# A change to a kernel

A Trainium2 kernel in Tile. Each change is traced through the code before it is run; then its result is given, and at the end why.

## The inputs

From the reference program:

~~~python
D_MODEL = 1024
BATCH = 1
SEQ = 512
DEPTH = 2
CHUNK = 64
Q_BLOCK = 128
PLE_DIM = 256
RMS_EPS = 1e-6
SB_HEADS = 8
SB_HEAD_DIM = 64
SB_WIDTH = SB_HEADS * SB_HEAD_DIM
DA_HEADS = 4
DA_HEAD_DIM = 64
DA_V_DIM = 2 * DA_HEAD_DIM
DA_QK_WIDTH = DA_HEADS * 2 * DA_HEAD_DIM
DA_WIDTH = DA_HEADS * DA_V_DIM
ROPE_THETA = 500000.0
ROPE_DIM = DA_HEAD_DIM // 4
N_GROUPS = 4
EXPERTS_PER_GROUP = 8
N_EXPERTS = N_GROUPS * EXPERTS_PER_GROUP
TOP_K = 2
EXPERT_HIDDEN = 256
MOE_BLOCK = 256
IN_SIZES = (SB_WIDTH, SB_WIDTH, SB_WIDTH, DA_QK_WIDTH, DA_QK_WIDTH, DA_WIDTH, D_MODEL, D_MODEL)
IN_WIDTH = sum(IN_SIZES)
IN_OFFSETS = tuple(int(o) for o in np.cumsum(IN_SIZES)[:-1])
DEPTH_2 = 1
EPS = 1e-6
D_FF = 2816
MLA_HEADS = 8
MLA_Q_RANK = 384
MLA_KV_RANK = 256
MLA_NOPE = 64
MLA_ROPE = 32
MLA_V = 64
MLA_THETA = 10000.0
MLA_WIDTH = MLA_HEADS * MLA_V
DIL_HEADS = 8
DIL_HEAD_DIM = 64
DIL_PATTERNS = ((128, 1), (512, 4), (2048, 16))
DIL_WIDTH = DIL_HEADS * DIL_HEAD_DIM
def setup_inputs(seed=0):
    out = dict(first_inputs(seed))
    for name, value in second_inputs(seed + 1).items():
        if name != "x":
            out[name + "_2"] = value
    return out
def setup_inputs(seed=0):
    import zlib
    import numpy as np
    out = dict(_drawn_inputs(seed))
    spreads = {}
    factors = {'b_router_group': 3.806, 'g_ple': 4.359, 'q_norm_g_2': 6.069, 'ffn2_post_g_2': 3.583}
    for name, (base, spread) in spreads.items():
        noise = np.random.default_rng([zlib.crc32(name.encode()), seed]).standard_normal(out[name].shape)
        drawn = base * np.exp(spread * noise) if base else spread * noise
        out[name] = __import__('jax').numpy.asarray(drawn.astype(out[name].dtype))
    for name, factor in factors.items():
        out[name] = (out[name] * factor).astype(out[name].dtype)
    return out
~~~

## The kernel

This version passes the check below. Parts that the changes do not touch are left out, as marked.

~~~python
import math
from contextlib import ExitStack
from itertools import chain
import ml_dtypes
import numpy as np
import concourse.bass as bass
from concourse import mybir
F = mybir.dt.float32
R = mybir.dt.float32r
BF = mybir.dt.bfloat16
I32 = mybir.dt.int32
U32 = mybir.dt.uint32
AF = mybir.ActivationFunctionType
ALU = mybir.AluOpType
AX = mybir.AxisListType
S = 512
NT = 4
D = 1024
KT = 8
DEPTH = 2
EPS = 1e-6
NE = 32
CAP = 64
ROUNDS = S // CAP
NRAW, NMORE = 3, 5
NSPLIT = 2
# ... lines 27 to 33 stand in the diff
    return (1.0 / (np.float32(theta) ** (np.arange(half, dtype=np.float32) / np.float32(half)))).astype(np.float32)
INV1 = (np.float32(500000.0) ** (-np.arange(0, 16, 2, dtype=np.float32) / np.float32(16))).astype(np.float32)
INV2 = _inv(500000.0, 8)
INVM = _inv(10000.0, 16)
def _cols(v):
    return np.ascontiguousarray(v.reshape(-1, 128).T)
def _stat(w, kt):
    m = w.shape[1] // 128
    return w.reshape(kt, 128, m, 128).transpose(2, 1, 0, 3).reshape(m, 128, kt * 128)
def _mov(w, kt):
    n = w.shape[1]
    return w.reshape(kt, 128, n).transpose(1, 0, 2).reshape(128, kt * n)
def _pair(a, b):
    return np.concatenate([a, b], axis=-1)
def constants():
# ... lines 49 to 51 left out
    k = np.concatenate([z(p == q), z(swap), z(p % 64 == q[:, :64]), np.broadcast_to(z(1 + np.arange(CAP)[None]), (128, CAP))], axis=1)
    tri = np.concatenate([-z(p >= q), z(p < q)], axis=1)
    r = np.arange(128)
    rot = r % 64 < 16
    cst = np.stack([np.where(rot, INV1[r % 8], 0), np.where(rot, INV2[r % 8], 0), rot * np.where(r % 16 < 8, -1.0, 1.0),
                    rot, ~rot, INVM[r % 16], np.where(r % 32 < 16, -1.0, 1.0)], axis=1)
# ... lines 58 to 60 left out
    tiles = lambda a: a.reshape(NT, 128, S).transpose(1, 0, 2)
# ... lines 62 to 64 left out
def layouts(i):
# ... lines 66 to 71 left out
    vec, at = [], {}
    def col(name, v):
        c = _cols(v)
        at[name] = (sum(x.shape[1] for x in vec), c.shape[1])
        vec.append(c)
# ... lines 77 to 89 left out
    wi, br, wo, pg, pw, wr, ex = [], [], [], [], [], [], []
    two = lambda t: t.reshape(-1, 2, 128, t.shape[2]).transpose(0, 2, 1, 3).reshape(-1, 128, 2 * t.shape[2])
    for l in range(DEPTH):
# ... lines 93 to 109 left out
        gu = np.concatenate([i["w_exp_gate"][l].reshape(NE, KT, 128, 256), i["w_exp_up"][l].reshape(NE, KT, 128, 256)],
                            axis=3).transpose(0, 2, 1, 3).reshape(NE, 128, 4096)
        dn = i["w_exp_down"][l].reshape(NE, 2, 128, 1024).transpose(0, 2, 1, 3).reshape(NE, 128, 2048)
        ex.append(np.concatenate([gu, dn], axis=2).reshape(NE, 128, 3, 2048).transpose(0, 2, 1, 3))
# ... lines 114 to 132 left out
    o["m_ukv"] = f(np.concatenate([_stat(i[n + "_2"][0], 2).transpose(1, 0, 2).reshape(128, 1024) for n in ("w_uk", "w_uv")],
                                  axis=1))
# ... lines 135 to 140 left out
    live = [[g, n, 0] for g, n in parts]
# ... lines 142 to 148 left out
        self.pool, self.bufs = pool, bufs
    def tile(self, shape, dt, tag, name, bufs=1):
        return self.pool.tile(shape, dt, tag=tag, name=name, bufs=self.bufs.get(tag, bufs))
class Ahead:
    def __init__(self, b, gain=None, back=None):
        self.b, self.gain, self.back = b, gain, back
        self.xs, self.t = [], 0
    def tile(self, x, square=True, quick=False):
        b, nc, t = self.b, self.b.nc, self.t
        if self.gain is not None:
            g = b.g(self.gain)[:, t:t + 1]
            hi, lo = b.pair()
            if quick:
                nc.vector.tensor_scalar(hi, x, g, None, op0=ALU.mult)
            else:
                nc.scalar.activation(hi, x, AF.Copy, scale=g)
            nc.vector.scalar_tensor_tensor(lo, x, g, hi.bitcast(F), op0=ALU.mult, op1=ALU.subtract)
            self.xs.append((hi, lo))
        if self.back is not None:
            nc.sync.dma_start(self.back[:, t], x)
        self.t += 1
        if square:
            self.square(t, x)
    def square(self, t, x):
        b, nc = self.b, self.b.nc
        if t == 0:
            self.sum = b.kp.tile([128, S], F, tag="ssq", name=b.name("ssq"), bufs=1)
            nc.scalar.activation(self.sum, x, AF.Square)
        else:
            sq = b.kp.tile([128, S], F, tag="ta", name=b.name("sq"), bufs=2)
            nc.scalar.activation(sq, x, AF.Square)
            if t == KT - 1:
                self.sums = [self.sum, sq]
            else:
                nc.vector.tensor_add(self.sum, self.sum, sq)
    def rstd(self, **kw):
        return self.b.rstd(self.sums, D, **kw)
# ... lines 186 to 190 left out
    def tile(self, x, square=True, quick=False):
        self.b.nc.sync.dma_start(self.out[:, self.t], x)
        self.t += 1
class Build:
    def __init__(self, tc, I, at, taps=None):
        self.tc, self.nc, self.I, self.at, self.taps = tc, tc.nc, I, at, taps
        self.ctx = ExitStack()
        self.uid = 0
        self.cp = self.ctx.enter_context(tc.tile_pool(name="const", bufs=1))
        self.pp = self.ctx.enter_context(tc.tile_pool(name="psum", bufs=1, space=bass.MemoryType.PSUM))
        self.used = [0] * 8
        self.banks(acc=2, s=3, t=3)
        self.dp = self.ctx.enter_context(tc.tile_pool(name="dram", bufs=1, space=bass.MemoryType.DRAM))
        self.xp = self.ctx.enter_context(tc.tile_pool(name="acts", bufs=1))
        self.wp = self.ctx.enter_context(tc.tile_pool(name="weights", bufs=1))
        self.kp = self.ctx.enter_context(tc.tile_pool(name="work", bufs=1))
        self.more, self.turn = None, 0
        self.wide = False
        self.behind = None
        self.first, self.pieces = None, {}
        self.set_users, self.set_load = [], None
    def name(self, s):
        self.uid += 1
        return f"{s}_{self.uid}"
    def table(self, which):
        ins = self.nc.scalar.preload_act_table_set(which)
        for i in self.set_users:
            self.order(ins, i)
        if self.set_load is not None and not self.set_users:
            self.order(ins, self.set_load)
        self.set_users, self.set_load = [], ins
    def order(self, later, earlier):
        self.tc.add_manual_dep(later.ins, earlier.ins.name,
                               mybir.DependencyInfo(mybir.DependencyClass.NoSync, mybir.DependencyReason.DATA),
                               reason="table sets")
    def act(self, out, in_, func, **kw):
        ins = self.nc.scalar.activation(out, in_, func, **kw)
        self.order(ins, self.set_load)
        self.set_users.append(ins)
        return ins
# ... lines 231 to 233 left out
    def pool(self, ctx, name, side="left", **bufs):
        return Pool(ctx.enter_context(self.tc.tile_pool(name=self.name(name), bufs=1, side=side, reuse_waits="tile")), bufs)
    def xtile(self, name="x"):
        return self.xp.tile([128, S], F, tag="x", name=self.name(name), bufs=KT)
    def pair(self, name="xs"):
        return (self.xp.tile([128, S], R, tag="xh", name=self.name(name + "h"), bufs=KT),
                self.xp.tile([128, S], R, tag="xl", name=self.name(name + "l"), bufs=KT))
    def banks(self, **n):
        banks = iter(range(8))
        self.rings = {tag: [next(banks) for _ in range(k)] for tag, k in n.items()}
        self.rings.setdefault("t", self.rings["s"])
        self.rings["wide"] = self.rings["acc"] + self.rings["s"]
    def acc(self):
        return self.ps("wide" if self.wide else "acc")
    def ps(self, tag):
        bank = min(self.rings[tag], key=lambda i: self.used[i])
        self.used[bank] = max(self.used) + 1
        return self.pp.tile([128, 512], F, tag=f"bank{bank}", name=self.name(tag), bufs=1)
    def load(self, ap, ring=None):
# ... lines 253 to 270 stand in the diff
        src = raw[:, c0:c0 + n]
        self.nc.scalar.copy(hi[:, :n], src)
        (lo_eng or self.nc.vector).tensor_sub(lo[:, :n], src, hi[:, :n].bitcast(F))
# ... lines 274 to 276 left out
    def parts(self, src, hi, lo, hi_eng=None, lo_eng=None):
        if (hi_eng or self.nc.scalar) is self.nc.scalar:
            self.nc.scalar.copy(hi, src)
        else:
            hi_eng.tensor_copy(hi, src)
        (lo_eng or self.nc.vector).tensor_sub(lo, src, hi.bitcast(F))
    def mm3(self, out, wh, wl, xh, xl, first, last):
        mm = self.nc.tensor.matmul
        mm(out, wh, xh, start=first, stop=False)
        mm(out, wh, xl, start=False, stop=False)
        mm(out, wl, xh, start=False, stop=last)
    def constants(self):
        nc, cp = self.nc, self.cp
        T = lambda shape, dt, name: cp.tile(shape, dt, name=name)
        def ld(name, dt=F, once=False):
            ap = self.I[name]
            t = T(list(ap.shape), dt, "in_" + name) if not once else self.kp.tile([128, 512], F, tag="ta", name=name, bufs=2)
            t = t[:, :ap.shape[1]]
# ... lines 295 to 298 left out
        self.ident, self.swap, self.fold, self.slots = k[:, 0:128], k[:, 128:256], k[:, 256:320], k[:, 320:320 + CAP]
# ... lines 300 to 305 left out
        self.negtri, self.before = T([128, 128], R, "negtri"), T([128, 128], R, "before")
        self.identr = T([128, 128], R, "identr")
# ... lines 308 to 316 left out
        lam = self.kp.tile([128, 512], F, tag="ta", name="lam", bufs=2)
# ... lines 318 to 330 left out
    def angles(self, name, pos, inv, sign, rows, tile):
        nc = self.nc
        ang, ps = tile(F), tile(I32)
        nc.sync.dma_start(ps, self.I[pos])
        nc.vector.tensor_copy(ang, ps)
        col = lambda c: self.cst[:, c:c + 1]
        nc.vector.tensor_scalar(ang, ang, col(inv), None, op0=ALU.mult)
        co, si = tile(F), ps.bitcast(F)
        self.trig(ang, co, si, tile(F), tile(F))
        nc.vector.tensor_scalar(si, si, col(sign), None, op0=ALU.mult)
# ... lines 341 to 350 left out
    def trig(self, ang, co, si, k, r):
# ... lines 352 to 357 left out
        c2 = float(np.float32(np.round((2 * math.pi - c1) * 2.0 ** 21) / 2.0 ** 21))
# ... lines 359 to 362 left out
        pi = 3.1415925
# ... lines 364 to 378 left out
        nc.vector.tensor_scalar(i, m.bitcast(I32), 1, None, op0=ALU.arith_shift_right)
        V = nc.vector
# ... lines 381 to 387 left out
        V.scalar_tensor_tensor(y, a, 5.0, y, op0=ALU.add, op1=ALU.mult)
# ... lines 389 to 408 left out
        nc.scalar.activation(out, pb, AF.Copy, scale=scale)
        return out
    def dense(self, acc, raw, c0, kt, xs, k0=0, first=True, last=True):
        done = 0
        while done < kt:
            n = min(kt - done, 8)
            wh, wl = self.pieces.pop((id(raw), c0), None) or self.split(raw, c0 + done * 128, n * 128)
            for j in range(n):
                k = done + j
                xh, xl = xs[k0 + k]
                s = slice(j * 128, (j + 1) * 128)
                self.mm3(acc, wh[:, s], wl[:, s], xh, xl, first and k == 0, last and k == kt - 1)
            done += n
# ... lines 422 to 427 left out
    def to_tokens(self, acc, pool):
        nc = self.nc
        raw = pool.tile([128, 512], F, tag="tsp", name=self.name("raw2"), bufs=2)
        nc.scalar.copy(raw, acc)
        pt = self.ps("t")
# ... lines 433 to 445 left out
    def roped(self, acc, scale, rb, tab, pool, tag):
        nc = self.nc
        T = lambda t: pool.tile([128, 512], F, tag=t, name=self.name(t), bufs=3)
        f, c = T("tsp"), T("ta")
        nc.vector.scalar_tensor_tensor(f, acc, scale, rb, op0=ALU.mult, op1=ALU.mult)
# ... lines 451 to 459 left out
        self.parts(f, hi, lo, lo_eng=self.nc.gpsimd)
# ... lines 461 to 463 left out
        mm = nc.tensor.matmul
# ... lines 465 to 467 left out
        rows = [slice(64 * h, 64 * h + 64) for h in heads]
# ... lines 469 to 484 left out
                ta = pool.tile([128, 512], F, tag="ta", name=self.name("ta"), bufs=2)[:, :w]
# ... lines 486 to 511 left out
    def differential(self, q, k, vs, lam, gs, pool, y):
        nc = self.nc
        mm = nc.tensor.matmul
        (qh, ql), (kh, kl) = q, k
        at = [pool.tile([128, 512], F, tag="u", name=self.name("at"), bufs=12) for _ in range(NT)]
        for qts in ((0, 1), (2,), (3,)):
# ... lines 518 to 521 left out
            ss = [self.ps("s")[:, :w] for _ in range(2)]
# ... lines 523 to 531 left out
            st = pool.tile([128, 3, len(qts), 2], F, tag=f"dst{len(qts)}", name=self.name("dst"), bufs=2)
            es = []
            for j, s in enumerate(ss):
                e = pool.tile([128, 512], F, tag="ta", name=self.name("ta"), bufs=2)
# ... lines 536 to 542 left out
            pt = self.ps("t")
# ... lines 544 to 558 left out
        of = pool.tile([128, 512], F, tag="tw", name=self.name("tw"), bufs=2)
        nc.scalar.copy(of, o)
        sq = pool.tile([128, 512], F, tag="ta", name=self.name("ta"), bufs=2)
# ... lines 562 to 564 left out
        nc.vector.scalar_tensor_tensor(y, of, gs, rb, op0=ALU.mult, op1=ALU.mult)
    def merge(self, ya, yb, back, pool, gates, branches, tile_of, rb, bias=None):
# ... lines 567 to 572 left out
                hi = yp.tile([128, S], R, tag="yh", name=self.name("yh"), bufs=8)
                lo = yp.tile([128, S], R, tag="yl", name=self.name("yl"), bufs=8)
# ... lines 575 to 601 left out
    def mixer1(self, l, pre, back):
        nc, tc = self.nc, self.tc
        with ExitStack() as c0:
          with ExitStack() as c:
            pool = self.pool(c, "mix", ta=3, tsp=3, tw=3, **{f"sp{i}{k}": 2 for i in "hl" for k in range(3)})
            W = self.I["w_in"][l]
            xs = pre.xs
# ... lines 609 to 615 left out
            def values(c0, vs):
                vs += [U() for _ in range(NT)]
                for m in range(4):
                    if m % 2 == 0:
                        raw = self.load(W[c0 + m // 2])
                    pt = self.to_tokens(tile_of(raw, m % 2), pool)
                    for t in range(NT):
                        nc.scalar.activation(vs[t][:, m * 128:(m + 1) * 128], pt[:, t * 128:(t + 1) * 128], AF.Copy,
                                             scale=r[:, t:t + 1])
# ... lines 625 to 635 left out
            gs = pool.tile([128, 1], F, tag="gs", name=self.name("gs"), bufs=1)
# ... lines 637 to 657 left out
            for m in range(4):
                ms = slice(m * 128, (m + 1) * 128)
                parts = [(self.sticks(*qks[m], va, m, pool, ya[m]), 3)]
# ... lines 661 to 665 left out
          with ExitStack() as c:
# ... lines 667 to 669 left out
            nxt = self.before_experts(l)
            for m in range(KT):
                if m % 2 == 0:
                    raw = self.load(self.I["w_o"][l, m // 2])
                acc = self.acc()
                self.dense(acc, raw, (m % 2) * 1024, KT, merged)
                nc.vector.tensor_add(x[m], acc, x[m])
                nxt.tile(x[m])
            self.wide = False
        return x, nxt
    def before_experts(self, l):
        nc = self.nc
        V = nc.vector
        self.ct, self.ce = ExitStack(), ExitStack()
        self.behind = None
        tok = self.pool(self.ct, "tok", "right")
        early = self.pool(self.ce, "early", "right")
        B = lambda shape, dt, tag, bufs=1: early.tile(shape, dt, tag=tag, name=self.name(tag), bufs=bufs)
        wf = B([128, KT, 36], F, "wf")
        nc.sync.dma_start(wf.rearrange("p k n -> p (k n)"), self.I["w_rt"][l])
        wr = B([128, KT, 128], R, "wr")
        nc.gpsimd.memset(wr.bitcast(F), 0.0)
        V.tensor_copy(wr[:, :, 0:36], wf)
        V.tensor_sub(wr[:, :, 36:72], wf, wr[:, :, 0:36].bitcast(F))
        fold36 = B([128, 36], F, "fold36")
# ... lines 695 to 721 stand in the diff
        order = lambda: tc.manual_schedule(engines={ET.PE, ET.Activation, ET.DVE})
        chunk = lambda e, q: ahead.pop(0) if ahead else self.load(W[l, e, q])
        raws, parts = {}, {}
        def split(e, n, lo_eng=None):
            if n % 2 == 0:
                raws[e, n // 2] = chunk(e, n // 2)
# ... lines 728 to 734 stand in the diff
        turns = {}
        def other(pool, shape, dt, tag):
            turns[tag] = 1 - turns.get(tag, 1)
            return pool(shape, dt, f"{tag}{turns[tag]}")
        def gather(n, rk):
            oh = other(P, [128, NT, GR, CAP], R, "oh")[:, :, :n]
            for t in range(NT):
                V.tensor_tensor(oh[:, t], self.slots[:, None, :].to_broadcast([128, n, CAP]),
                                rk[:, t, :, None].to_broadcast([128, n, CAP]), op=ALU.is_equal)
            tags.reverse()
            xe = [self.xp.tile([128, GR, 128], R, tag=tags[0], name=self.name("xe"), bufs=KT)[:, :n] for k in range(KT)]
            rs = other(P, [128, GR, CAP], F, "rs")[:, :n]
            def steps():
                w = n * CAP
                for k in range(KT):
                    pg = self.ps("t")
                    ks = slice(k * 128, (k + 1) * 128)
                    for i, hx in enumerate(self.rows):
                        for t in range(NT):
                            mm(pg[:, i * w:(i + 1) * w], hx[:, t, ks], oh[:, t].rearrange("p e s -> p (e s)"),
                               start=(i == 0 and t == 0), stop=(i == 1 and t == NT - 1), skip_group_check=True)
                    src = pg[:, 0:2 * w].rearrange("p (i e s) -> p e i s", i=2, e=n)
# ... lines 757 to 759 left out
                    else:
                        nc.scalar.copy(dst, src)
                    yield
                pr = self.ps("t")
                for i in range(2):
                    for t in range(NT):
                        mm(pr[:, 0:n * CAP], rr[:, t, i:i + 1].to_broadcast([128, 128]), oh[:, t].rearrange("p e s -> p (e s)"),
                           start=(i + t == 0), stop=(i == 1 and t == NT - 1))
                nc.scalar.copy(rs.rearrange("p e s -> p (e s)"), pr[:, 0:n * CAP])
                yield
            return oh, xe, rs, steps()
        def hidden(xe, weights, out):
            acc = self.ps("acc")
            for k in range(KT):
                wh, wl = weights(k)
                mm(acc, xe(k), wh, start=(k == 0), stop=False)
                mm(acc, xe(k), wl, start=False, stop=(k == KT - 1))
                if k % 2:
                    yield
# ... lines 779 to 785 stand in the diff
            hid = X([128, 4, CAP], F, "hid", 2)
            V.tensor_tensor(hid, pf[:, 0:4 * CAP].rearrange("p (j s) -> p j s", j=4), rs[:, None, :].to_broadcast([128, 4, CAP]),
                            op=ALU.mult)
            act(hid[:, 0:2], hid[:, 0:2], AF.Silu)
            V.tensor_mul(hid[:, 0:2], hid[:, 0:2], hid[:, 2:4])
            yield
            ps = self.ps("s")
            for j in range(2):
                ws = [weights(j, i) for i in range(2)]
# ... lines 795 to 811 stand in the diff
                                             in_=y, in_offset=None, bounds_check=2 * S - 1, oob_is_err=False)
            for o in scat:
                tc.declare_no_dep(s.ins, o.ins, reason="each slot has a row of its own")
            scat.append(s)
        cm = ExitStack()
        cm.enter_context(order())
        with ExitStack() as c2:
# ... lines 819 to 825 stand in the diff
                mm(pl, wr[:, t], xs[t][1], start=False, stop=(t == KT - 1))
            def early():
                for t in range(KT - 2):
                    router(t)
            r = pre.rstd(between=early, cols=128)
            router(KT - 2)
            router(KT - 1)
            def to_rows():
                for k in range(KT):
                    for part, dst in zip(xs[k], self.rows):
                        pk = self.ps("s")
                        for t in range(NT):
                            ts = slice(t * 128, (t + 1) * 128)
                            mm(pk[:, ts], part[:, ts], self.identr, start=True, stop=True)
                        nc.scalar.copy(dst[:, :, k * 128:(k + 1) * 128], pk.rearrange("p (t f) -> p t f", f=128))
                        yield
            some = to_rows()
            lf = T([128, S], F, "lf")
            nc.scalar.copy(lf, pl)
            for _ in range(NPRE):
                next(some)
            pt = self.ps("t")
            for t in range(NT):
                mm(pt[:, t * 36:(t + 1) * 36], lf[0:72, t * 128:(t + 1) * 128], fold36[0:72], start=True, stop=True)
# ... lines 850 to 860 left out
            st = P([128, 8, NT], F, "st")
            cur = lambda a, n: a[:, :, None].to_broadcast([128, NT, n])
# ... lines 863 to 871 left out
            sg = first(G, 4, ramp[:, 0:4], st[:, 0], "sg")
            V.tensor_scalar(sg, sg, -NEGBIG, NEGBIG, op0=ALU.mult, op1=ALU.add)
            em = T([128, NT, 32], F, "em")
            V.tensor_tensor(em.rearrange("p t (g e) -> p t g e", g=4), E.rearrange("p t (g e) -> p t g e", g=4),
                            sg[:, :, :, None].to_broadcast([128, NT, 4, 8]), op=ALU.add)
            s1 = first(em, 32, ramp[:, 4:36], st[:, 2], "s1")
            em2 = T([128, NT, 32], F, "em2")
            V.scalar_tensor_tensor(em2, s1, 3 * NEGBIG, em, op0=ALU.mult, op1=ALU.add)
            s2 = first(em2, 32, ramp[:, 4:36], st[:, 3], "s2")
            ar = P([128, NT, 32], R, "ar")
            V.tensor_add(ar, s1, s2)
            a = ar.bitcast(F)
            pr = self.ps("t")
            flat = lambda v: v.rearrange("p t e -> p (t e)")
            mm(pr[:, 0:128], self.before, flat(ar), start=True, stop=False, skip_group_check=True)
            for j in range(NT - 1):
                n = NT - 1 - j
                mm(pr[:, (j + 1) * 32:128].rearrange("p (t e) -> p t e", e=32), self.onesr,
                   ar[:, j:j + 1, :].to_broadcast([128, n, 32]), start=False, stop=(j == NT - 2), skip_group_check=True)
            split(0, 0, nc.gpsimd)
            rank = P([128, NT, 32], F, "rank")
            V.scalar_tensor_tensor(flat(rank), pr[:, 0:128], 1.0, flat(a), op0=ALU.add, op1=ALU.mult)
# ... lines 894 to 900 stand in the diff
            V.tensor_copy(rr[:, :, 0], r)
            V.tensor_sub(rr[:, :, 1], r, rr[:, :, 0].bitcast(F))
# ... lines 903 to 913 stand in the diff
        over = X([128, 1], I32, "over")
        def most():
            pt = self.ps("t")
            for j in range(NT):
                mm(pt[:, 0:32], self.onesr, ar[:, j], start=(j == 0), stop=(j == NT - 1))
            mx = X([128, 1], F, "most")
            V.tensor_reduce(mx, pt[:, 0:32], axis=AX.X, op=ALU.max)
            V.tensor_copy(over, mx)
        def further():
# ... lines 923 to 929 stand in the diff
                    V.tensor_scalar(rk2, rk2, float(-CAP), None, op0=ALU.add)
# ... lines 931 to 941 stand in the diff
                                nc.sync.dma_start(t, W[l, bass.ds(e, 1), q, :, i * 512:i * 512 + 512].rearrange("o p n -> (o p) n"))
                                return t
# ... lines 944 to 950 stand in the diff
                                out=rows, out_offset=bass.IndirectOffsetOnAxis(ap=idx[0:CAP, :1], axis=0),
                                in_=y[0:CAP], in_offset=None, bounds_check=2 * S - 1, oob_is_err=False)
# ... lines 953 to 975 stand in the diff
                    for _ in range(3):
                        next(first)
                    next(front)
                    split(e, 2)
                    next(first)
                    next(first)
                    next(front)
                    split(e, 3)
                    next(first)
                    next(first)
# ... lines 986 to 992 stand in the diff
                        nxt = gather(GR, rank[:, :, e0 + GR:e0 + 2 * GR])
                    next(front)
                    next(front)
                    step((0, 0, 2, 1)[i] if late else 1)
# ... lines 997 to 1004 stand in the diff
                for _ in front:
                    pass
                if e + 1 < e1:
                    split(e + 1, 1)
                if not (late and e == e0):
                    step((0, 3, 1, 2)[i] if late else (1, 1, 1, 2)[i])
# ... lines 1011 to 1022 stand in the diff
        last = run(range(0, MID), start)
# ... lines 1024 to 1063 stand in the diff
        g = pool.tile([128, S], F, tag="tg", name=self.name("tg"), bufs=4)
        self.nc.vector.tensor_mul(g, acc, rb)
        if bias is None:
            self.act(g, g, AF.Sigmoid)
# ... lines 1068 to 1070 left out
    def embedding(self, l, tag):
        T = lambda dt: self.xp.tile([128, S], dt, tag=tag, name=self.name("pe"), bufs=KT)
        self.emb = []
        for t in range(2):
            f, hi, lo = T(F), T(R), T(R)
# ... lines 1076 to 1094 stand in the diff
            pool = self.pool(c, "ple")
            rb = self.spread(pre.rstd())
            self.table("sigmoid_and_others")
            self.wide = True
# ... lines 1099 to 1105 stand in the diff
                nc.vector.tensor_add(x[m], x[m], g)
                nxt.tile(x[m])
            self.wide = False
    def final_norm(self, x, pre, nxt):
        rb = self.spread(pre.rstd())
        g = self.g("g_final")
        for t in range(KT):
            self.nc.vector.scalar_tensor_tensor(x[t], x[t], g[:, t:t + 1], rb, op0=ALU.mult, op1=ALU.mult)
            nxt.tile(x[t])
    def post_norm(self, x, f, pre, gname, half, nxt):
        nc = self.nc
        rb = self.spread(pre.rstd(), scale=0.5 if half else 1.0)
        g = self.g(gname)
        for t in range(KT):
            nc.vector.scalar_tensor_tensor(f[t], f[t], g[:, t:t + 1], rb, op0=ALU.mult, op1=ALU.mult)
            (nc.gpsimd if t % 2 == 0 and t else nc.vector).tensor_add(x[t], x[t], f[t])
            nxt.tile(x[t], False, t < 2)
        for t in range(KT):
            nxt.square(t, x[t])
    def ffn(self, x, n, pre, nxt):
        nc = self.nc
        V = nc.vector
        NH = 22
        with ExitStack() as c:
            pool = self.pool(c, "ffn")
            xs = pre.xs
# ... lines 1132 to 1143 left out
                a = self.kp.tile([128, S], F, tag="ta", name=self.name("a"), bufs=2)
# ... lines 1145 to 1155 left out
            fs, sums = [], Ahead(self)
# ... lines 1157 to 1167 left out
    def softmax_pair(self, q, k, rows, vs, m, scale, pool, y, cnt=None, neg=None):
        nc = self.nc
        V = nc.vector
        mm = nc.tensor.matmul
        T = lambda shape, tag, bufs: pool.tile(shape, F, tag=tag, name=self.name(tag), bufs=bufs)
        heads = range(2)
        o = self.ps("o")
        for qt in range(NT):
# ... lines 1176 to 1179 left out
            ss = [self.ps("s") for _ in heads]
# ... lines 1181 to 1186 left out
            for h, s in enumerate(ss):
                st = T([128, 4], "sst", 4)
# ... lines 1189 to 1202 left out
                pt = self.ps("t")
# ... lines 1204 to 1214 left out
    def mixer2(self, pre, back, nxt):
        nc, tc = self.nc, self.tc
        V = nc.vector
        with ExitStack() as c0:
          xs = pre.xs
          with ExitStack() as c:
# ... lines 1221 to 1224 left out
            T = lambda shape, dt, tag, bufs: pool.tile(shape, dt, tag=tag, name=self.name(tag), bufs=bufs)
# ... lines 1226 to 1379 left out
def program(tc, I, O, at, taps=None, stop=None):
# ... lines 1381 to 1393 left out
        back = I["xT"]
# ... lines 1395 to 1432 left out
    lay, at = layouts({k: np.asarray(v) for k, v in inputs.items()})
    nc = bacc.Bacc("TRN2", target_bir_lowering=False, num_devices=1)
    I = {k: nc.dram_tensor(f"in_{k}_dram", v.shape, mybir.dt.from_np(v.dtype), kind="ExternalInput").ap()
         for k, v in lay.items()}
# ... lines 1437 to 1442 left out
~~~

## The check

Each version is built for the chip and then run in the instruction-level simulator with its race detector on. The run must end, and the outputs must be finite and agree with the reference within bounds. A version can fail by a data race, a semaphore race, a deadlock, NaN or inf, wrong values, a read of memory that it has not written, or a refusal by the build. The simulator fills memory that was never written with NaN and refuses most reads of bytes that still belong to an earlier tile. Tile gives a tile its slot at its first write; tiles of one tag take their slots in the order in which the code first writes them, while other ready work may be reordered; a deadlock over slots is found when the kernel is built. The race detector takes semaphore waits and drains, with what follows from them, as order. Queue order serves between TensorE's matmuls and transposes, except in the row-tile case below; on another engine it does not order a compute instruction's write after an earlier compute instruction's read, whatever the distance. It also counts as data races, when nothing orders them, two engines on one PSUM bank and 32-partition quadrant, reads included; two matmuls from different row tiles of one tiling mode into one bank and quadrant; and two Pool instructions in which different Q7 cores both read or both write the same 16 partitions, the cores being counted from each operand's start partition. A wait on an engine's compute instruction covers its earlier compute instructions. Most reads of SBUF or PSUM bytes last written under another tensor's name are refused, padding included.

## Change 1, to the kernel above

~~~diff
--- before.py
+++ after.py
@@ -27,7 +27,7 @@
 MID = 24
 NPOST = 2
 NPRE = 3
-AHEAD = 2
+NEMB = 3
 NEGBIG = -1e30
 BF16 = ml_dtypes.bfloat16
 def _inv(theta, half):
@@ -253,18 +253,19 @@
         if self.first is not None:
             t, self.first = self.first, None
             return t
-        if ring is None and self.more is not None:
-            self.turn = (self.turn + 1) % (NRAW + NMORE)
-        if ring == "more" or (ring is None and self.more is not None and self.turn >= NRAW):
-            t = self.more.tile([128, 2048], F, tag="more", name=self.name("more"), bufs=NMORE)
-        else:
-            t = self.wp.tile([128, 2048], F, tag="raw", name=self.name("raw"), bufs=NRAW)
+        t = self.buffer(F, ring)
         n = ap.shape[-1]
         dma = self.nc.sync.dma_start(t[:, :n], ap)
         if self.behind is not None:
             self.tc.add_manual_dep(dma.ins, self.behind.name, mybir.DependencyInfo(
                 mybir.DependencyClass.NoSync, mybir.DependencyReason.DATA), reason="behind the experts' results")
         return t
+    def buffer(self, dt, ring=None):
+        if ring is None and self.more is not None:
+            self.turn = (self.turn + 1) % (NRAW + NMORE)
+        if ring == "more" or (ring is None and self.more is not None and self.turn >= NRAW):
+            return self.more.tile([128, 2048], dt, tag="more", name=self.name("more"), bufs=NMORE)
+        return self.wp.tile([128, 2048], dt, tag="raw", name=self.name("raw"), bufs=NRAW)
     def split(self, raw, c0, n, lo_eng=None):
         hi = self.wp.tile([128, 1024], R, tag="whi", name=self.name("whi"), bufs=NSPLIT)
         lo = self.wp.tile([128, 1024], R, tag="wlo", name=self.name("wlo"), bufs=NSPLIT)
@@ -695,27 +696,30 @@
         V.tensor_add(fold36, self.ident[:, 0:36], self.ident[:, 36:72])
         self.router = wr, fold36
         self.rows = [tok.tile([128, NT, D], R, tag=tag, name=self.name(tag)) for tag in ("hth", "htl")]
+        self.out = self.dp.tile([2 * S, D], F, name=self.name("rows"))
+        zero = self.rows[0].bitcast(F)[:, 0:1]
+        nc.gpsimd.memset(zero, 0.0)
+        for i in range(4):
+            nc.sync.dma_start(self.out[i * 256:(i + 1) * 256].rearrange("(n p) d -> p n d", p=128),
+                              zero.to_broadcast([128, 2, D]))
         return Ahead(self, f"g_ffn{l}")
     def moe(self, l, x, pre, nxt):
         with ExitStack() as c:
             self.more = self.pool(c, "more")
             self.turn = NRAW - 1
-            with ExitStack() as c2:
-                gates, rows = self.experts(l, pre, c2)
-            emb = self.embed(l, c)
-            pre = Ahead(self, f"g_ple{l}")
-            self.combine(x, gates, rows, pre)
+            xs, pre = pre, Ahead(self, f"g_ple{l}")
+            emb = self.experts(l, x, xs, pre, c)
             self.ple(l, x, emb, pre, nxt)
             self.more = None
         return x
-    def experts(self, l, pre, c):
+    def experts(self, l, x, pre, ple, cl):
         nc, tc = self.nc, self.tc
         mm = nc.tensor.matmul
         V = nc.vector
         W = self.I["w_ex"]
+        c = ExitStack()
         pool = self.pool(c, "plan")
         P = lambda shape, dt, tag, bufs=1: pool.tile(shape, dt, tag=tag, name=self.name(tag), bufs=bufs)
-        gates = self.kp.tile([128, 2, NT], F, tag="gates", name=self.name("gates"), bufs=1)
         wr, fold36 = self.router
         xs = pre.xs
         ET = mybir.EngineType
@@ -728,7 +732,7 @@
                 if n == 2:
                     raws[e, 2] = chunk(e, 2)
             parts[e, n] = self.split(raws[e, n // 2], n % 2 * 1024, 1024, lo_eng)
-        rows = self.dp.tile([2 * S, D], F, name=self.name("rows"))
+        rows = self.out
         scat = []
         GR = 4
         tags = ["xh", "xl"]
@@ -779,7 +783,7 @@
             gu = X([128, 512], F, "gu", 2)
             nc.scalar.copy(gu, acc)
             out.append(gu)
-        def result(gu, rs, weights, y, act):
+        def result(gu, rs, gs, weights, y, act):
             pf = self.ps("t")
             for j in range(4):
                 mm(pf[:, j * CAP:(j + 1) * CAP], gu[:, j * 128:(j + 1) * 128], self.fold, start=True, stop=True)
@@ -795,17 +799,20 @@
                 for i in range(2):
                     mm(ps[i * CAP:(i + 1) * CAP], hid[:, j], ws[i], start=(j == 0), stop=(j == 1), skip_group_check=True)
             yield
-            nc.scalar.copy(y[:, 0:512], ps[0:CAP])
-            V.tensor_copy(y[:, 512:1024], ps[CAP:2 * CAP])
+            nc.scalar.activation(y[:, 0:512], ps[0:CAP], AF.Copy, scale=gs[0:CAP])
+            V.tensor_scalar(y[:, 512:1024], ps[CAP:2 * CAP], gs[CAP:2 * CAP], None, op0=ALU.mult)
         def places(oh, i, col, n):
             pi = self.ps("t")
             for t in range(NT):
-                mm(pi[:, 0:2], oh[:, t, i:i + 2].rearrange("p e s -> p (e s)"), col(t), start=(t == 0), stop=(t == NT - 1))
-            idx = X([128, 1], I32, "idx", 3)
+                mm(pi[:, 0:6], oh[:, t, i:i + 2].rearrange("p e s -> p (e s)"), col(t).rearrange("p e i -> p (e i)"),
+                   start=(t == 0), stop=(t == NT - 1))
+            idx, gs = X([128, 1], I32, "idx", 3), X([128, 2], F, "gs", 2)
             for j in range(n):
                 ss = slice(j * CAP, (j + 1) * CAP)
-                V.tensor_scalar(idx[ss], pi[ss, j:j + 1], -1.0, 4096.0, op0=ALU.mult, op1=ALU.add)
-            return idx
+                for h in range(2):
+                    V.tensor_reduce(gs[h * CAP:(h + 1) * CAP, j:j + 1], pi[ss, 3 * j + 1:3 * j + 3], axis=AX.X, op=ALU.add)
+                V.tensor_scalar(idx[ss], pi[ss, 3 * j:3 * j + 1], -1.0, 4096.0, op0=ALU.mult, op1=ALU.add)
+            return idx, gs
         def scatter(y, idx):
             n = y.shape[0]
             s = nc.gpsimd.indirect_dma_start(out=rows, out_offset=bass.IndirectOffsetOnAxis(ap=idx[0:n, :1], axis=0),
@@ -819,7 +826,7 @@
             late = self.pool(c2, "late")
             T = lambda shape, dt, tag, bufs=1: late.tile(shape, dt, tag=tag, name=self.name(tag), bufs=bufs)
             ahead = [self.load(W[l, i // 3, i % 3], "more" if i < NMORE else "raw") for i in range(NMORE + NRAW)]
-            self.table("silu_and_others")
+            self.table("natural_log_exp_and_others")
             pl = self.ps("acc")
             def router(t):
                 mm(pl, wr[:, t], xs[t][0], start=(t == 0), stop=False)
@@ -894,7 +901,7 @@
             nxt = gather(GR, rank[:, :, 0:GR])
             for _ in some:
                 pass
-            ge = P([128, NT, 4], F, "ge")
+            ge = T([128, NT, 4], F, "ge")
             V.tensor_tensor(ge, G, cur(st[:, 0], 4), op=ALU.subtract)
             V.tensor_sub(st[:, 4], st[:, 3], st[:, 2])
             rr = P([128, NT, 2], R, "rr")
@@ -903,11 +910,23 @@
             base = T([128, NT], F, "base")
             nc.gpsimd.iota(base, pattern=[[-256, NT]], base=4096, channel_multiplier=-2, allow_small_or_imprecise_dtypes=True)
             V.tensor_tensor(em, a, cur(base, 32), op=ALU.mult)
-            dest = P([128, NT, 32], R, "dest")
-            V.tensor_sub(dest, em, s2)
+            give = P([128, NT, 32, 3], R, "give")
+            V.tensor_sub(give[:, :, :, 0], em, s2)
             split(0, 1)
             start = nxt[3]
             next(start)
+            self.act(ge, ge, AF.Exp)
+            self.act(st[:, 4], st[:, 4], AF.Exp)
+            self.table("silu_and_others")
+            V.tensor_reduce(st[:, 1], ge, axis=AX.X, op=ALU.add)
+            V.scalar_tensor_tensor(st[:, 5], st[:, 4], 1.0, st[:, 1], op0=ALU.add, op1=ALU.mult)
+            V.reciprocal(st[:, 5], st[:, 5])
+            V.tensor_mul(st[:, 6], st[:, 5], st[:, 4])
+            V.tensor_tensor(s1, s1, cur(st[:, 5], 32), op=ALU.mult)
+            V.tensor_tensor(s2, s2, cur(st[:, 6], 32), op=ALU.mult)
+            V.tensor_add(s1, s1, s2)
+            V.tensor_copy(give[:, :, :, 1], s1)
+            V.tensor_sub(give[:, :, :, 2], s1, give[:, :, :, 1].bitcast(F))
         self.ce.close()
         exp = self.pool(c, "exp")
         X = lambda shape, dt, tag, bufs=1: exp.tile(shape, dt, tag=tag, name=self.name(tag), bufs=bufs)
@@ -923,7 +942,7 @@
             v = nc.values_load(over[0:1, 0:1], min_val=0, max_val=S)
             with tc.If(v > CAP):
                 rk2 = X([128, NT, NE], F, "rk2")
-                rc, dc = X([128, NT, 2], F, "rc"), X([128, NT, 2], R, "dc")
+                rc, dc = X([128, NT, 2], F, "rc"), X([128, NT, 2, 3], R, "dc")
                 nc.gpsimd.memset(rc, -1.0)
                 V.tensor_copy(rk2, rank)
                 with tc.For_i(1, ROUNDS, 1) as rnd:
@@ -931,11 +950,11 @@
                     with tc.If(v > rnd * CAP):
                         with tc.For_i(0, NE, 1) as e:
                             V.tensor_copy(rc[:, :, 0:1], rk2[:, :, bass.ds(e, 1)])
-                            V.tensor_copy(dc, dest[:, :, bass.ds(e, 1)].bitcast(F).to_broadcast([128, NT, 2]))
+                            V.tensor_copy(dc, give[:, :, bass.ds(e, 1), :].bitcast(F).to_broadcast([128, NT, 2, 3]))
                             oh, xe, rs, steps = gather(2, rc)
                             for _ in steps:
                                 pass
-                            idx = places(oh, 0, lambda t: dc[:, t], 1)
+                            idx, gs = places(oh, 0, lambda t: dc[:, t], 1)
                             y = other(X, [128, D], F, "y")
                             def piece(q, i):
                                 t = self.kp.tile([128, S], F, tag="ta", name=self.name("piece"), bufs=2)
@@ -944,7 +963,7 @@
                             out = []
                             for _ in hidden(lambda k: xe[k][:, 0], lambda k: self.split512(piece(k // 4, k % 4)), out):
                                 pass
-                            for _ in result(out[0], rs[:, 0], lambda j, i: piece(2, 2 * j + i), y[0:CAP],
+                            for _ in result(out[0], rs[:, 0], gs[:, 0:1], lambda j, i: piece(2, 2 * j + i), y[0:CAP],
                                             nc.scalar.activation):
                                 pass
                             nc.gpsimd.indirect_dma_start(
@@ -953,23 +972,45 @@
                 tags.reverse()
                 for t in ("oh", "rs", "y"):
                     turns[t] = 1 - turns[t]
+        who, rest = [], []
+        def kept(oh):
+            self.ct.close()
+            last = self.pool(cl, "last", "right")
+            self.last = lambda shape, tag, dt=F, bufs=1: last.tile(shape, dt, tag=tag, name=self.name(tag), bufs=bufs)
+            for i in range(0, GR, 2):
+                po = self.ps("t")
+                for t in range(NT):
+                    mm(po[:, t * 128:(t + 1) * 128], oh[:, t, i:i + 2].rearrange("p e s -> p (e s)"), self.identr,
+                       start=True, stop=True)
+                w = self.last([128, S], "who", R, 2)
+                nc.scalar.copy(w, po)
+                who.append(w)
+        def end(y):
+            buf = self.buffer(R)
+            for i in range(2):
+                fs = slice(i * 512, i * 512 + 512)
+                self.parts(y[:, fs], buf[:, fs], buf[:, 1024 + i * 512:1536 + i * 512])
+            rest.append((buf[:, 0:1024], buf[:, 1024:2048], who[len(rest)]))
         def run(experts, first, y=None, idx=None):
             nonlocal nxt
             out, back = [], iter(())
             e0, e1 = experts.start, experts.stop
             for e in experts:
                 i = e % GR
+                ending = e + GR >= NE
                 if i == 0:
                     oh, xe, rs, _ = nxt
                     late = e0 == e and first
                     nxt = None
                     if not late:
                         nxt = gather(GR, rank[:, :, e + GR:e + 2 * GR]) if e + GR < NE else None
-                    if e + GR >= NE:
+                    if ending:
                         self.embedding(l, tags[1])
                 def step(n=1):
                     for _ in range(n if nxt else 0):
                         next(nxt[3], None)
+                def where():
+                    return places(oh, i, lambda t: give[:, t, e:e + 2], 2)
                 front = hidden(lambda k: xe[k][:, i], lambda k: [w[:, k % 2 * 512:k % 2 * 512 + 512] for w in parts[e, k // 2]], out)
                 done = None
                 if late and e == e0:
@@ -986,7 +1027,9 @@
                 else:
                     if e % 2 == 0:
                         done = y, idx
-                        idx = places(oh, i, lambda t: dest[:, t, e:e + 2], 2)
+                        idx, gs = where()
+                        if e == NE - GR:
+                            kept(oh)
                         y = other(X, [128, D], F, "y")
                     split(e, 2)
                     if late and i == 1:
@@ -997,8 +1040,10 @@
                     split(e, 3)
                     for _ in back:
                         pass
-                    if done:
+                    if done and e <= NE - GR:
                         scatter(*done)
+                    elif done:
+                        end(done[0])
                 next(front)
                 if e + 1 < e1:
                     split(e + 1, 0)
@@ -1011,12 +1056,18 @@
                 else:
                     next(first)
                     y = other(X, [128, D], F, "y")
-                back = result(out.pop(), rs[:, i], lambda j, i, e=e: raws[e, 2][:, j * 1024 + i * 512:j * 1024 + i * 512 + 512],
+                    idx, gs = where()
+                if e > NE - GR:
+                    next(fill, None)
+                back = result(out.pop(), rs[:, i], gs[:, i % 2:i % 2 + 1],
+                              lambda j, i, e=e: raws[e, 2][:, j * 1024 + i * 512:j * 1024 + i * 512 + 512],
                               y[i % 2 * CAP:i % 2 * CAP + CAP], self.act)
                 next(back)
                 if late and e == e0:
-                    idx = places(oh, i, lambda t: dest[:, t, e:e + 2], 2)
                     most()
+            if e1 == NE:
+                next(fill, None)
+                next(fill, None)
             for _ in back:
                 pass
             return y, idx
@@ -1024,40 +1075,40 @@
         cm.close()
         ahead = [self.load(W[l, MID + i // 3, i % 3]) for i in range(NRAW + NMORE)]
         further()
+        emb = []
+        fill = self.embed(l, emb, cl)
         with order():
             split(MID, 0)
             split(MID, 1)
-            scatter(*run(range(MID, NE), None, *last))
-        self.table("natural_log_exp_and_others")
-        self.act(ge, ge, AF.Exp)
-        V.tensor_reduce(st[:, 1], ge, axis=AX.X, op=ALU.add)
-        self.act(st[:, 4], st[:, 4], AF.Exp)
-        V.scalar_tensor_tensor(st[:, 5], st[:, 4], 1.0, st[:, 1], op0=ALU.add, op1=ALU.mult)
-        V.reciprocal(gates[:, 0], st[:, 5])
-        V.tensor_mul(gates[:, 1], gates[:, 0], st[:, 4])
-        self.ct.close()
-        return gates, rows
-    def combine(self, x, gates, rows, nxt):
-        nc = self.nc
-        with ExitStack() as c:
-            pool = self.pool(c, "comb")
+            y, _ = run(range(MID, NE), None, *last)
+            end(y)
+            c.close()
+            dma = None
             for t in range(NT):
-                yt = pool.tile([128, 2, D], F, tag="yt", name=self.name("yt"), bufs=NT)
+                yt = self.last([128, 2, D], "yt", F, 3)
                 dma = nc.sync.dma_start(yt, rows[t * 256:(t + 1) * 256].rearrange("(p k) d -> p k d", k=2))
                 for half in range(2):
                     a, b = (yt[:, i, half * 512:half * 512 + 512] for i in range(2))
-                    nc.scalar.activation(a, a, AF.Copy, scale=gates[:, 0, t:t + 1])
-                    nc.vector.scalar_tensor_tensor(b, b, gates[:, 1, t:t + 1], a, op0=ALU.mult, op1=ALU.add)
+                    nc.gpsimd.tensor_add(a, a, b)
                     pt = self.ps("s")
                     for j in range(4):
-                        nc.tensor.transpose(pt[:, j * 128:(j + 1) * 128], b[:, j * 128:(j + 1) * 128], self.ident)
+                        nc.tensor.transpose(pt[:, j * 128:(j + 1) * 128], a[:, j * 128:(j + 1) * 128], self.ident)
                     for j in range(4):
                         xt = x[half * 4 + j][:, t * 128:(t + 1) * 128]
-                        nc.vector.tensor_add(xt, pt[:, j * 128:(j + 1) * 128], xt)
-                    if t == NT - 1:
-                        for j in range(4):
-                            nxt.tile(x[half * 4 + j])
-        self.behind = dma.ins
+                        V.tensor_add(xt, pt[:, j * 128:(j + 1) * 128], xt)
+            self.behind = dma.ins
+            for j in range(KT):
+                js = slice(j * 128, (j + 1) * 128)
+                acc = self.ps("s")
+                for i, (yh, yl, w) in enumerate(rest):
+                    mm(acc, yh[:, js], w, start=(i == 0), stop=False)
+                    mm(acc, yl[:, js], w, start=False, stop=(i == 1))
+                next(fill, None)
+                V.tensor_add(x[j], acc, x[j])
+                ple.tile(x[j])
+            for _ in fill:
+                pass
+        return emb
     def kept(self):
         return self.dp.tile([128, KT, S], F, name=self.name("back"))
     def sigmoid_of(self, acc, rb, pool, bias=None):
@@ -1076,19 +1127,27 @@
             self.nc.sync.dma_start(f, self.I["pT"][l, :, t])
             self.parts(f, hi, lo)
             self.emb.append((hi, lo))
-    def embed(self, l, c):
+    def embed(self, l, emb, c):
         nc = self.nc
-        pool = self.pool(c, "emb", "right")
         pw = self.load(self.I["w_pw"][l])
-        emb = []
+        pool = None
         for m in range(KT):
-            acc = self.acc()
-            self.dense(acc, pw, m * 256, 2, self.emb)
-            e = pool.tile([128, S], F, tag="emb", name=self.name("emb"), bufs=KT)
+            acc = self.ps("acc")
+            w = self.kp.tile([128, 512], R, tag="ta", name=self.name("pw"), bufs=2)
+            wh, wl = w[:, 0:256], w[:, 256:512]
+            self.parts(pw[:, m * 256:(m + 1) * 256], wh, wl)
+            for k in range(2):
+                self.mm3(acc, wh[:, k * 128:(k + 1) * 128], wl[:, k * 128:(k + 1) * 128], *self.emb[k], k == 0, k == 1)
+                if k == 0:
+                    yield
+            if m < NEMB:
+                e = self.last([128, S], "emb", F, NEMB)
+            else:
+                pool = pool or self.pool(c, "emb")
+                e = pool.tile([128, S], F, tag="emb", name=self.name("emb"), bufs=KT - NEMB)
             nc.scalar.copy(e, acc)
             emb.append(e)
-        self.ahead = [self.load(self.I["w_pg"][l, m]) for m in range(AHEAD)]
-        return emb
+            yield
     def ple(self, l, x, emb, pre, nxt):
         nc = self.nc
         with ExitStack() as c:
@@ -1099,7 +1158,7 @@
             for m in range(KT):
                 acc = self.acc()
                 if m % 2 == 0:
-                    pg = self.ahead.pop(0) if self.ahead else self.load(self.I["w_pg"][l, m // 2])
+                    pg = self.load(self.I["w_pg"][l, m // 2])
                 self.dense(acc, pg, (m % 2) * 1024, KT, pre.xs)
                 g = self.sigmoid_of(acc, rb, pool)
                 nc.vector.tensor_mul(g, g, emb[m])
~~~

### Trace

1. Inventory, in diff order.
 - `AHEAD` goes and `NEMB = 3` comes.
 - `load` hands slot choice to `buffer(dt, ring)`, tags "more" (5) and "raw" (3).
 - `before_experts` creates `self.out` in DRAM, zeroes one [128, 1, D] slice of `self.rows[0]` and DMAs it over all 1024 rows.
 - `moe` makes the next `Ahead` early and passes it as `ple`; `experts` owns its own `ExitStack` `c`.
 - `result` scales by `gs`; `places` makes 6 PSUM columns and the tile `gs`, tag "gs", 2 buffers.
 - The table load becomes the exp set, then silu after the gates; `give` [128,4,32,3] replaces `dest`.
 - `further` carries triples.
 - `kept` closes `tok`, opens pool "last" on the right and transposes one-hots to `who`. `end` splits a result into `buffer(R)`.
 - `run` scatters up to expert 28, then calls `end`, and pulls the generator `fill`.
 - The tail, now under `order()`, combines rows, multiplies `rest` by `who`, pulls `fill` and calls `ple.tile`.
 - `embed` becomes a generator using tag "ta" and `self.ps("acc")`. `ple` loads `w_pg` plainly.

2. Zeroed rows: does any DRAM row stay unwritten? Each of the four DMAs covers 256 rows, 2 x 128, so 4 x 256 = 1024 = `2 * S`. The source slice is written by `nc.gpsimd.memset(zero, 0.0)` under the same tile's name, and the scatters go to the same tile `rows = self.out`, so the overlap is tracked. Tokens of experts 28 to 31 in the first round leave zero rows, which are then added harmlessly.

3. Gates: `ge` moves into the `late` pool, and its uses (`AF.Exp`, `tensor_reduce`) now sit before that block ends. `s1` becomes the combined gate after `give[..., 0]` was taken from `em` and `s2`; the overwriting of `s2` comes later in the code and is a tracked dependency. `give[..., 1]` and `[..., 2]` are high and low parts, each written before `where()` first reads. Nothing is unwritten.

4. `places`: columns for slot half j are 3j, 3j+1, 3j+2; the index reads 3j, and the reduce reads 3j+1 to 3j+3, which is two columns. With n = 2 the columns reach 5, inside `pi[:, 0:6]`. Both halves h of `gs` are written for each j over j's 64 rows. `result` reads `gs[0:CAP]` with `ps[0:CAP]` on ScalarE and `gs[CAP:]` with `ps[CAP:]` on VectorE, so scalar and data partitions agree. Both engines may read PSUM. One pair's `gs` overlaps the next pair's while `back` finishes, which 2 buffers allow.

5. `kept` at e = 28: are the rows of `tok` still wanted? The gather for 28..31 has 8 + 1 = 9 steps. In the group 24..27 `late` is false, so each expert takes `step(1)` and then `(1, 1, 1, 2)[i]`, in all 4 + 5 = 9. The gather is drained, and at 28 `nxt = None`. `self.ct.close()` therefore follows the last use.

6. Pool nesting: does the left "emb" pool open while "plan" and "exp" are open? `embed` yields twice per m. Pulls in `run` come at e = 29, 30, 31 and twice at the end: 5. Pull 5 stops in the middle of m = 2. The pool is made in m = 3's second half, pull 8, which lies in the j loop after `c.close()`. The order of opening and closing holds. `self.last` exists before pull 2 makes the first `e`.

7. Tag "ta", 2 slots: `w` of m and the squares share it. In the j loop and the `for _ in fill` after it the sequence is `w3`, sq1, sq2, `w4`, sq3, sq4, `w5`, sq5, sq6, `w6`, sq7, `w7`. `w3` is read out at j = 2, before sq2 is written; sq1 is consumed by its add before `w4`. At the end sq7 stays live in `self.sums`, and `w7` takes the slot of `w6`. No blockage arises on this tag.

8. Results kept: at e = 28 `done` holds 26/27 and is scattered. At e = 30 `done` is 28/29 and goes to `end`; after the loop `end(y)` handles 30/31. `rest` and `who` both have length 2 in matching order. Overflow rounds of these experts still scatter in `further`.

9. Tags "xh" and "xl", 8 slots each: does the interleaved `embed` fit beside the new pairs? `gather` does `tags.reverse()` and puts `xe` in `tags[0]`; at e = 28 `self.embedding(l, tags[1])` puts six tiles in the other tag: two `f` and four hi/lo parts. `self.emb` keeps the four. Every m of `embed` reads them in `self.mm3(acc, ..., *self.emb[k], ...)`, so none is released before m = 7. In the earlier version all eight m ran before `combine` called the first `nxt.tile`; now they are interleaved.

10. Pulls against pairs. The j loop makes pull 6 + j, then `ple.tile(x[j])`, whose gain is set (`Ahead(self, f"g_ple{l}")`), so `b.pair()` takes one "xh" and one "xl" slot per j. These pairs are kept in `self.xs` for `ple`, and none is released in the loop. In the embedding's tag, 8 - 4 = 4 slots are available at best, the two `f` slots counted as free.
 - j = 0: pull 6, m = 2 finished; pair 0 takes slot 1 of the 4.
 - j = 1: pull 7, first half of m = 3; pair 1.
 - j = 2: pull 8, m = 3 finished; pair 2.
 - j = 3: pull 9, first half of m = 4; pair 3 takes the last slot.
 - j = 4: pull 10, m = 4 finished; pair 4 finds eight live tiles: four of `self.emb`, four pairs.

11. Can the slot for pair 4 come free? Only after m = 5, 6 and 7 have read `self.emb`. These come at pulls 11, 13 and in `for _ in fill`, after pair 4 in the code. Each needs its `w`, made by `self.parts(pw[...], wh, wl)`: `nc.scalar.copy` on ScalarE and `tensor_sub` on VectorE. Pair 4 is written by `nc.scalar.activation(hi, ...)` (or VectorE for `quick`, not set here) and by `nc.vector.scalar_tensor_tensor(lo, ...)`.

12. Does anything let the later work pass? The loop stands inside `with order():`, which is `tc.manual_schedule(engines={ET.PE, ET.Activation, ET.DVE})`, so these three engines appear held to code order. If the embedding's tag is "xh", ScalarE stands at pair 4's `hi` and the copy for `w5` stands behind it. If it is "xl", VectorE stands at `lo` and the subtraction for `w5` behind it. The Trainium skill states that ScalarE and VectorE queues are strict FIFO, so nothing passes at run time either. Pair 4 waits on m = 7, which waits on `w5`, which waits on pair 4: a cycle over slots. The other tag holds group 28's `xe`, all free after expert 31, and does not help, since tags are separate.

13. Remaining: `buffer(R)` and the `w_pw` load take freed "raw"/"more" slots; the two `rest` buffers end with the j loop. Embed's accumulators alternate over two "acc" banks with the hidden products, each evacuated before reuse. `nc.gpsimd.tensor_add(a, a, b)` is on SBUF only, as GpSimd requires.

14. Weighing: gates, indices, pool nesting and "ta" close. The fault left is step 12's, certain on every schedule that keeps code order on ScalarE and VectorE; only a looser meaning of `manual_schedule` would lift it. The forecast is a deadlock over the slots of "xh" or "xl", found when the kernel is built.

Verdict before the run: it deadlocks (chance of passing: 17 in 100).

### Result

The version deadlocked.

~~~text
DeadlockException: Deadlock detected!
Tile whi_1685_7537 (needed by I-7539, InstTensorCopy from kernel.py::273) is waiting for a slot of tag 'whi' of pool 'weights' (bufs=2); all of that tag's slots are held by whi_1670_7452, whi_1677_7493.
Tile raw_1740_7832 (needed by I-7833, InstDMACopy from kernel.py::258) is waiting for a slot of tag 'raw' of pool 'weights' (bufs=3); all of that tag's slots are held by raw_1571_7037, raw_1699_7621, raw_1714_7707.
Tile wide_1668_7449 (needed by I-7456, InstMatmult from kernel.py::286) is waiting for a slot of tag 'bank4' of pool 'psum' (bufs=1); all of that tag's slots are held by s_1639_7340.
Tile xsl_1637_7334 (needed by I-7336, InstTensorScalarPtr from kernel.py::165) is waiting for a slot of tag 'xl' of pool 'acts' (bufs=8); all of that tag's slots are held by pe_1510_6826, pe_1511_6827, pe_1513_6832, pe_1514_6833, xsl_1614_7256, xsl_1620_7275, xsl_1626_7296, xsl_1632_7316.
If the tiles on a line above must be live at the same time, raise bufs= for their tag or give some of them another tag.
  line 1497, in kernel: with tile.TileContext(nc) as tc:
~~~

## Trying a fix

Steps 10 to 12 found it. `xsl_1637_7334` is pair 4's `lo`; its tag `xl` is held by the four `pe` tiles of `self.emb` and four earlier `xsl` tiles. The other lines follow from it. A repair must finish `fill`'s sixteenth pull before pair 4.

~~~diff
--- before.py
+++ after.py
@@ -1104,5 +1104,6 @@
                     mm(acc, yh[:, js], w, start=(i == 0), stop=False)
                     mm(acc, yl[:, js], w, start=False, stop=(i == 1))
-                next(fill, None)
+                for _ in range(3):
+                    next(fill, None)
                 V.tensor_add(x[j], acc, x[j])
                 ple.tile(x[j])
~~~

Five pulls precede the loop, and three per j reach sixteen at j = 3, so m = 7 has read `self.emb` before pair 4 needs a slot; two per j would reach only fifteen by j = 4. On "ta", `w5` and sq1 coexist in two slots, and `w6` comes after `w5` is read. The "emb" pool still opens after `c.close()`. A race or a space fault hidden by the deadlock remains the main risk. Chance of passing: 70 in 100.

The patched version passed the check.

The run confirms that the slot cycle is gone; the patched version was not run on a chip. The cause's "must finish `fill`'s sixteenth pull" is too strong: pull 15 reads `self.emb[0]` for the last time, which frees enough for pair 4, and the message also names repairs that leave the order alone, more slots or another tag. The patch cures the fault and keeps the change, but gives up the overlap of `embed` with the trips after j = 3. Draining `fill` before the loop would likely also serve.

## Why change 1 failed

The deciding rule is that a slot comes free only after its tile's last reader, and that reader must be reachable in the code order that `order()` keeps. It comes from the code and the message. Before the change `embed` ran to its end before `combine` took a pair, so no reader of the parts stood behind a pair.

On a chip. The build stops while the instructions are being ordered, so no program exists and nothing reaches a chip.

The trace in hindsight. Steps 9 to 12 decided it. The message settles what step 12 left open: the tag is "xl", the waiter is `lo`, and VectorE's branch is the one that blocks.

Step 12 rested partly on an inference about `manual_schedule` ("appear held to code order"), which the deadlock bears out for VectorE. The patched version bears out that the places closed in steps 2 to 6, 8 and 13 do not fail there. Its order of "ta" tiles differs from step 7's, so its pass does not test that order, but the failing message lists no wait on "ta".

To carry over. When a generator's remaining work is interleaved with a loop that takes slots of the same tag under a fixed engine order, count the live tiles on each trip and check that the generator's last reads come in code order before the trip that needs their slots.
